# A change to a kernel

A Trainium2 kernel in raw Bass. Each change is traced through the code before it is run; then its result is given, and at the end why.

## The inputs

From the reference program:

~~~python
D_MODEL = 1024
BATCH = 1
SEQ = 512
DEPTH = 1
GRID_W = 64
CTX_LEN = 256
HEAD_DIM = 64
N_Q_HEADS = 8
N_KV_HEADS = 2
Q_PER_KV = N_Q_HEADS // N_KV_HEADS
ATTN_WIDTH = N_Q_HEADS * HEAD_DIM
KV_WIDTH = N_KV_HEADS * HEAD_DIM
WINDOW = 128
BLOCK = 128
ROPE_BASE = 10000.0
ROPE_PAIRS = HEAD_DIM // 4
CONV_WIDTH = D_MODEL // 2
CONV_K = 3
PEER_HEADS = 8
PEER_KEY_DIM = 256
PEER_N_KEYS = 128
PEER_N_EXPERTS = PEER_N_KEYS * PEER_N_KEYS
PEER_TOPK = 16
PEER_CHUNK = 128
N_MOD = 6
EPS = 1e-6
NEG_INF = -1e30
PROJ_SIZES = (ATTN_WIDTH, KV_WIDTH, KV_WIDTH, CONV_WIDTH, CONV_WIDTH, CONV_WIDTH, D_MODEL, D_MODEL)
PROJ_WIDTH = sum(PROJ_SIZES)
PROJ_SPLITS = tuple(int(s) for s in np.cumsum(PROJ_SIZES)[:-1])
KV_START = ATTN_WIDTH
KV_END = ATTN_WIDTH + 2 * KV_WIDTH
DEPTH_2 = 2
CHUNK = 64
N_MIXERS = 2
MLSTM_HEADS = 4
MLSTM_DK = 128
MLSTM_DV = 256
CONV_W = 4
POOL_WINDOWS = (2, 4, 8, 16)
POOL_GROUPS = 4
POOL_GW = D_MODEL // POOL_GROUPS
MEM_LEN = 256
XATTN_HEADS = 4
def setup_inputs(seed=0):
    out = dict(first_inputs(seed))
    for name, value in second_inputs(seed + 1).items():
        if name != "x":
            out[name + "_2"] = value
    return out
def setup_inputs(seed=0):
    import zlib
    import numpy as np
    out = dict(_drawn_inputs(seed))
    spreads = {}
    factors = {'attn_sink': 8.0,
     'final_g': 2.722,
     'mlstm_norm_g_2': 137.648,
     'pool_scale_2': 62.54,
     'mlp_b1_2': 8.0,
     'mlp_b2_2': 6.344}
    for name, (base, spread) in spreads.items():
        noise = np.random.default_rng([zlib.crc32(name.encode()), seed]).standard_normal(out[name].shape)
        drawn = base * np.exp(spread * noise) if base else spread * noise
        out[name] = jnp.asarray(drawn.astype(out[name].dtype))
    for name, factor in factors.items():
        out[name] = (out[name] * factor).astype(out[name].dtype)
    return out
~~~

## The kernel

This version passes the check below. Parts that the changes do not touch are left out, as marked.

~~~python
from contextlib import ExitStack
import concourse.bass as bass
from concourse import mybir
import numpy as np
ALU = mybir.AluOpType
ACT = mybir.ActivationFunctionType
AX = mybir.AxisListType
F32 = mybir.dt.float32
F32R = mybir.dt.float32r
U32 = mybir.dt.uint32
P = 128
D = 1024
KB = D // P
T = 512
TT = T // P
# ... lines 16 to 24 left out
HP = 16
KEYS = 128
PICKS = 128
UNIT = 32
NPICKS = T // P * PICKS
UNITS = NPICKS // UNIT
EARLY = NPICKS // 2
MEM_AT, MEM_EVERY = 96, 8
H = T // 2
# ... lines 34 to 47 left out
_CONST = {}
# ... lines 49 to 52 left out
    _CONST[_name] = (_at, _n)
# ... lines 54 to 89 left out
    for half in range(2):
# ... lines 91 to 102 left out
SECTIONS, DONE, NTILES = plan()
# ... lines 104 to 122 left out
def pick_ends():
    first, last = SECTIONS["lstm0"][0], SECTIONS["lstm1"][0]
    weights = {"lstm0": 1.7, "core0": 2.4, "lout0": 1.2, "xq0": 1.6, "xo0": 1.2, "mlp0": 0.95, "pool0": 2.0, "xq1": 1.7,
               "xo1": 1.2}
    names = list(weights) + ["lstm1"]
    length = {n: weights[a] for a, b in zip(names, names[1:]) for n in range(SECTIONS[a][0], SECTIONS[b][0])}
# ... lines 129 to 132 left out
    head = EARLY + 10
    ends, at = {first - 1: (EARLY, head)}, 0.0
    def by(at):
        return head + round((NPICKS - head) * at / total)
    for n in range(first, last):
# ... lines 138 to 140 left out
        at += gaps.get(n, 0)
        ends[n] = (end, by(at) if n in gaps else end)
    assert ends[last - 1][1] == NPICKS
    return ends
PICK_ENDS = pick_ends()
# ... lines 146 to 155 stand in the diff
        if p == EARLY:
            free.remove(7)
        if p == SPLIT_PICKS:
            for slot in (12, 13, 14, 15):
                free.remove(slot)
        if p in SLOT_OPENS:
            free.insert(0, SLOT_OPENS[p])
        slots.append(free.pop(0))
        free.append(slots[-1])
    before, uses, last = [], [], {}
    for p, slot in enumerate(slots):
        before.append(last.get(slot))
        uses.append(slots[:p + 1].count(slot))
        last[slot] = p
    return slots, before, uses
# ... lines 171 to 176 stand in the diff
LATE_UNITS = 14
TOP_AT = {u: 2 + 18 * (u - 1) if u < LATE_UNITS else EARLY + 1 + 11 * (u - LATE_UNITS) for u in range(1, UNITS)}
TOP_UNIT = {at: u for u, at in TOP_AT.items()}
N3 = 6
SEMAPHORES = (
# ... lines 182 to 186 left out
    "probs_ready", "turned_copied", "turned", "conv_split", "merge_split", "keys_in", "key_scores_copied",
    "key_scores", "split2", "tokens_turned", "tokens_copied", "picked", "gates_ready", "dotted", "gelu_ready", "weighed",
    "diagonal", "pick_used", "pick_added", "peer_copied", "peer_turned", "experts_in0", "experts_in1", "experts_in2",
# ... lines 190 to 198 left out
    "conv_in", "best_ready", "best_exp", "mem_in", "peer_added",
# ... lines 200 to 202 left out
def build(nc, a, out):
    ctx = ExitStack()
    with ctx:
# ... lines 206 to 208 left out
        def sem(name):
            return sems[name]
        w32 = sb("w32", [P, RING, 1024])
        split_slots_at = nc.sbuf_base
# ... lines 213 to 216 left out
        split_at = nc.sbuf_base
        xhi = sb("xhi", [P, KB, T], F32R)
# ... lines 219 to 224 stand in the diff
        vecs = sb("vecs", [P, NVEC])
        mod = sb("mod", [P, 48, 2])
        gain = sb("gain", [P, 3, KB])
        arena_at = nc.sbuf_base
# ... lines 229 to 235 stand in the diff
                                      for j, name in enumerate(("xhi_h", "xlo_h", "yhi_h", "ylo_h")))
        y_h = placed("y_h", [P, KB, H], split_at + 4 * 12288)
# ... lines 238 to 240 left out
        def const(name, rows=P):
            at, n = _CONST[name]
            return consts[0:rows, at:at + n]
# ... lines 244 to 248 left out
        ident, ones = const("ident"), const("ones")
        def ar(at, n):
            return arena[:, at:at + n]
        def tiles_of(at, *shape):
# ... lines 253 to 255 left out
            return ar(at, n).rearrange("p (" + " ".join(names) + ") -> p " + " ".join(names), **sizes)
        mod_w = tiles_of(0, 12, 1024)
        mod_pairs = [ar(0, 2048), ar(2048, 2048)] + [acc[:, 4 * j:4 * j + 4, :].rearrange("p k t -> p (k t)")
                                                     for j in range(2)]
        cond_rows = [acc[:, 4 * j:4 * j + 4, CT:2 * CT] for j in range(2)]
# ... lines 261 to 263 left out
        k_rope = ar(6144, T)
        k_ctx = ar(6656, CT)
        v_tok = tiles_of(6912, TT, P)
# ... lines 267 to 270 left out
        probsT = ar(11012, 640)
        sink8 = small[:, 60:68]
        scores_all = tiles_of(0, TT, HP, KEYS)
        flat_acc = acc[:, :, :].rearrange("p k t -> p (k t)")
# ... lines 275 to 284 stand in the diff
        bests = [[place[:, 32 * j:32 * j + 32] for j in range(4)] for place in (const("perm"), ar(12808, 128))]
        ranks = const("iota")[:, 0:TOPK], ar(12936, TOPK)
        shifts, totals = (small[:, 44:46], small[:, 52:54]), (small[:, 46:48], small[:, 54:56])
# ... lines 288 to 294 stand in the diff
            return place[:, half * T:(half + 1) * T]
        memT = flat_acc[:, 2048:4096].rearrange("p (k t) -> p k t", k=KB)
        mem_raw = flat_acc[:, 0:512].rearrange("p (a t) -> p a t", a=2)
        mv = tiles_of(8192, 2, D)
        mk = tiles_of(10240, KB, CT)
        wh = work[:, :, :].rearrange("p k t -> p (k t)")[:, 0:8 * H].rearrange("p (k t) -> p k t", k=8)
        acc_h = flat_acc[:, 0:KB * H].rearrange("p (k t) -> p k t", k=KB)
        lq, lk = tiles_of(0, 4, H), tiles_of(2048, 4, T)
        lv = tiles_of(4096, TT, D)
        row_sum = lk[:, :, H:T]
# ... lines 305 to 309 left out
        frow, mrow = const("cos", 4)[:, 0:H], const("sin", 4)[:, 0:H]
# ... lines 311 to 316 left out
        def unit(u):
            m, g, qt = u // 8, u // 4 % 2, u % 4
            return m, g, qt, max(0, qt - 1), min(TT - 1, qt + 1)
        def bank(b):
            return psum[:, b, :]
        def out_bank(o):
# ... lines 323 to 328 stand in the diff
            return 2 if 3 <= ni < 3 + N3 else 4
        def conv_out(i):
# ... lines 331 to 358 left out
        def free(ins, o):
            ins.then_inc(bank_free[OUT_BANK[o]], 1)
        def wait_read(eng, o, shift=0):
            eng.wait_ge(bank_free[OUT_BANK[o]], OUT_TURN[o] + 1 + shift)
        class Steps:
            def __init__(self, eng, name):
                self.eng, self.sem, self.n, self.turn = eng, sem(name), 0, 0
            def __call__(self, ins):
                ins.then_inc(self.sem, 1)
# ... lines 368 to 370 left out
        def mix_window(eng, step, k, half, pad, y, done):
            w = WINDOWS[k // 2]
            x, tail = xres[:, k, H * half:H * half + H], ptail[:, k, :]
            step(eng.tensor_tensor(pad[:, 0, 17:], x[:, 1:H], x[:, 0:H - 1], ALU.add))
            step(eng.tensor_tensor(pad[:, 0, 16:17], x[:, 0:1], tail[:, 15:16], ALU.add))
            step(eng.tensor_tensor(pad[:, 0, 1:16], tail[:, 1:16], tail[:, 0:15], ALU.add))
# ... lines 377 to 399 left out
        def _(sp):
# ... lines 401 to 403 left out
            sp.dma_start(acc[:, :, CT:2 * CT], conds.broadcast_to((P, 8, CT))).then_inc(sem("conds_in"), 16)
            sp.dma_start(acc[:, :, 0:CT], a["ctxT"].rearrange("(k p) t -> p k t", p=P)).then_inc(sem("ctx_in"), 16)
# ... lines 406 to 443 left out
        def _(pool):
# ... lines 445 to 447 left out
            def gather(p):
                if p % UNIT == 0:
                    pool.wait_ge(sem("picked"), p // UNIT + 1)
                slot, q = SLOT[p], SLOT_BEFORE[p]
# ... lines 452 to 458 stand in the diff
                    pool.wait_ge(sem("picked"), UNITS)
                elif q is not None:
                    slot_left(q)
                pool.indirect_dma_start(
                    out=slots[slot], out_offset=None, in_=a["experts"],
                    in_offset=bass.IndirectOffsetOnAxis(ap=indices[:, p:p + 1], axis=0),
                ).then_inc(sem(f"experts_in{slot}"), 16)
            def slot_left(q):
                if q % PICKS == PICKS - 1:
                    pool.wait_ge(sem("peer_turned"), 2 * (q // PICKS) + 2)
                elif on_dve(q):
                    pool.wait_ge(sem("pick_added"), ON_DVE[q] + 1)
                else:
                    pool.wait_ge(sem("pick_used"), ON_PE[q] + 1)
# ... lines 473 to 483 left out
        def _(pe):
# ... lines 485 to 504 left out
            XH, XL = (lambda k: xhi[:, k, :]), (lambda k: xlo[:, k, :])
            YH, YL = (lambda k: yhi[:, k, :]), (lambda k: ylo[:, k, :])
            CH, CL = (lambda k: yhi[:, k, 0:CT]), (lambda k: ylo[:, k, 0:CT])
            def linear(n, o, XH=XH, XL=XL, cols=T, ready=None):
                wait_tile(pe, n)
                wait_bank(pe, o)
                feature_product(out_bank(o)[:, 0:cols], n % RING, XH, XL, range(KB), ready=ready,
                                last_sem=tile_done)
            def linear_group(n, outs, ready, XH=XH, XL=XL, cols=T):
                for m, oo in enumerate(outs):
                    wait_tile(pe, n + m)
                    wait_bank(pe, oo)
                for k in range(KB):
                    pe.wait_ge(ready[0], ready[1] + k + 1)
                    for m, oo in enumerate(outs):
                        dst, s = out_bank(oo)[:, 0:cols], (n + m) % RING
                        if XL is None:
                            mm = pe.matmul(dst, w32[:, s, k * P:(k + 1) * P], XH(k), start=(k == 0),
                                           stop=(k == KB - 1))
                        else:
                            pe.matmul(dst, whi[:, s, k, :], XH(k), start=(k == 0), stop=False)
                            pe.matmul(dst, whi[:, s, k, :], XL(k), start=False, stop=False)
                            mm = pe.matmul(dst, wlo[:, s, k, :], XH(k), start=False, stop=(k == KB - 1))
                        if k == KB - 1:
                            mm.then_inc(tile_done, 1)
# ... lines 530 to 549 left out
            def norm_spread(ni, cols=T, to=None):
                pe.wait_ge(sem("root_ready"), ni + 1)
                spread(bank(to or norm_bank(ni) + 1), stats[ni % 2][:, 0:4], cols).then_inc(sem("inverse_spread"), 1)
# ... lines 553 to 651 left out
            for i in range(12):
                linear(SECTIONS[f"conv{i}"][0], conv_out(i))
                attn_slot(i)
            n, o = SECTIONS["gates"]
            for i in range(16):
                linear(n + i, o + 2 * i)
# ... lines 658 to 671 left out
            for m in range(KB):
                linear(n + m, o + m, ready=(sem("merge_split"), 0) if m == 0 else None)
            norm_sums(2)
            norm_spread(2)
            n, o = SECTIONS["pq"]
            def key_scores(m):
                wait_read(pe, SECTIONS["pq"][1] + m)
                if m == 0:
# ... lines 680 to 687 stand in the diff
                if t == 0:
                    pe.wait_ge(sem("ident_ready"), 1)
                for half in range(2):
                    i = 2 * t + half
                    if i >= 2:
                        pe.wait_ge(sem("tokens_copied"), i - 1)
                    for k in range(4):
                        dst = bank(4 + half)[:, k * P:(k + 1) * P]
# ... lines 696 to 726 stand in the diff
                    pe.wait_ge(sem("peer_added"), 8 * t)
                pe.wait_ge(sem("diagonal"), ON_PE[p] + 1)
                for half in range(2):
                    for q in (p - 1, p):
                        for r in range(2):
                            rows = slice(64 * r, 64 * r + 64)
                            to = 64 * (r ^ (q % 2))
                            mm = pe.matmul(psum[to:to + 64, 4 + 2 * r + half, :], diag(q)[rows, :],
                                           slots[SLOT[q]][rows, D + half * T:D + (half + 1) * T], start=(c == 1),
                                           stop=(c == PICKS - 1))
                        if half:
                            mm.then_inc(sem("pick_used"), 1)
            def turn_peer(t):
                if t >= TT // 2:
                    pe.wait_ge(sem("pick_added"), ON_DVE[PICKS * t + PICKS])
                    pe.wait_ge(sem("peer_copied"), 4 * t)
                for half in range(2):
                    if t < TT // 2:
                        pe.wait_ge(sem("peer_copied"), 2 * t + half + 1)
                    for k in range(4):
                        f = slice(k * P, (k + 1) * P)
                        if t < TT // 2:
                            mm = pe.transpose(bank(peer_bank(t) + half)[:, f], peer_tokens(t, 0, half)[:, f], ident)
                            continue
                        for r in range(2):
                            c = k * P + 64 * r
                            pe.matmul(bank(peer_bank(t) + half)[:, c:c + 64], peer_tokens(t, r, half)[:, f], const("pair"),
                                      start=True, stop=False)
                            mm = pe.matmul(bank(peer_bank(t) + half)[:, c:c + 64], row_sum[:, 2 * half + k // 2, k % 2 * P:k % 2 * P + P],
                                           ident[:, 64 * r:64 * r + 64], start=False, stop=True)
                    mm.then_inc(sem("peer_turned"), 1)
            def turn_copied(m, o, src, tiles, turned, at=4):
                wait_read(pe, o + m)
# ... lines 760 to 767 stand in the diff
                m, at = (p - MEM_AT) // MEM_EVERY, (p - MEM_AT) % MEM_EVERY
                if 0 <= m < 2 * KB and at == 0:
                    if m == 0:
                        pe.wait_ge(sem("mem_in"), 16)
                    linear(n + m, o + m, lambda k: memT[:, k, :], None, CT)
# ... lines 773 to 775 left out
            summed = EARLY
            def sum_picks(n, more=0):
                nonlocal summed
                while summed < min(picks_by(n) + more, picks_by(n, True)):
                    expert_sum(summed)
# ... lines 781 to 792 left out
            def half_linear(n, o, xs):
                linear(n, o, *xs, H)
                sum_picks(n)
            def half_linear_group(half, n, outs, ni):
                ready = (sem(f"split{ni}"), 0) if half else (sem("affine_done"), 8 * ni)
                linear_group(n, outs, ready, *x_of(half), H)
            def half_lstm_in(half):
# ... lines 800 to 810 left out
                for t in range(HT):
                    mm = pe.transpose(bank(side(half))[:, 4 * t:4 * t + 4], arow[:, t * P:(t + 1) * P],
                                      const("ident", 4)[:, 0:4])
# ... lines 814 to 1034 left out
            linear_group(n, range(o, o + 4), (sem(f"split{ni}"), 0))
# ... lines 1036 to 1055 left out
        def _(act):
            step = Steps(act, "act_step")
            def upper_after(n, turn=0):
                n += RING
                if n >= NTILES or direct(n):
                    return
                s = n % RING
                if n == DIRECT.stop:
                    act.wait_ge(sem("pick_used"), ON_PE[SPLIT_PICKS])
                    act.wait_ge(sem("pick_added"), ON_DVE[SPLIT_PICKS])
                act.wait_ge(w_loaded[s], turn * 64 + 16 * (n // RING + 1))
                if n >= RING:
                    act.wait_ge(tile_done, turn * 16 + (n + 1 - RING))
                act.activation(whi[:, s, :, :].rearrange("p k n -> p (k n)"), w32[:, s, :], ACT.Copy)\
                    .then_inc(sem("w_upper"), 1)
# ... lines 1071 to 1083 left out
            def affine(ni, scale, bias, dst, cols=T, last=None, between=None, order=range(KB), w=work):
                for i, k in enumerate(order):
# ... lines 1086 to 1088 left out
                    to = w[:, i % 2, 0:cols] if dst is None else dst(k)
# ... lines 1090 to 1099 left out
            act.activation(acc[:, :, CT:2 * CT], acc[:, :, CT:2 * CT], ACT.Silu).then_inc(sem("cond_ready"), 1)
# ... lines 1101 to 1111 left out
            def copy_product(dst, o, cols=T, func=ACT.Copy, **more):
                wait_product(act, o)
                free(act.activation(dst, out_bank(o)[:, 0:cols], func, **more), o)
# ... lines 1115 to 1144 left out
            act.activation(v_tok.rearrange("p t n -> p (t n)"), bank(7), ACT.Copy).then_inc(sem("values_copied"), 1)
# ... lines 1146 to 1156 left out
            def attn_copy(u):
# ... lines 1158 to 1162 left out
                act.activation(probsT[:, 0:w], wide(6, 640)[:, 0:w], ACT.Copy).then_inc(sem("turned_copied"), 1)
# ... lines 1164 to 1173 left out
            for i in range(12):
                if 1 <= i <= 8:
                    reload_mod_pair(7 + i)
                if i % 3 == 0:
# ... lines 1178 to 1180 left out
                    copy_product(cgate[:, c % 2, :], conv_out(i))
                attn_slot(i)
                upper_after(SECTIONS[f"conv{i}"][0])
            n, o = SECTIONS["gates"]
            for i in range(16):
                dst = acc[:, i // 2, :] if i % 2 == 0 else gv[:, i // 2, :]
                copy_product(dst, o + 2 * i, func=ACT.Sigmoid)
                attn_slot(12 + i)
                upper_after(n + i)
            for i in range(28, 34):
                attn_slot(i)
            for m in range(KB):
                upper_after(first_tile("branch") + m)
            squares(2, lambda k: xres[:, k, :], ready=lambda k: wait_read(act, SECTIONS["mix"][1] + k),
                    also=lambda k: upper_after(first_tile("mix") + k))
            root(2)
            act.wait_ge(sem("mod_ready"), 4)
            affine(2, lambda k: gain[:, 2, k:k + 1], lambda k: mod[:, 24 + k, 0:1], None)
            act.dma_start(sub_keys, a["keysT"]).then_inc(sem("keys_in"), 16)
# ... lines 1200 to 1206 stand in the diff
                    i = 2 * t + half
# ... lines 1208 to 1226 stand in the diff
                for h in range(2):
                    act.activation(best_e[:, 16 * h:16 * h + 16], best[:, 16 * h:16 * h + 16], ACT.Exp,
                                   bias=shifts[u // LATE_UNITS][:, h:h + 1],
                                   accum_out=totals[u // LATE_UNITS][:, h:h + 1])\
                        .then_inc(sem("best_exp"), 1)
            def expert_weight(p):
                c = p % (2 * UNIT)
                act.wait_ge(sem("dotted"), p + 1)
                act.activation(gelus[:, c:c + 1], inner[:, c:c + 1], ACT.Gelu).then_inc(sem("gelu_ready"), 1)
                if p % UNIT == 0:
                    act.wait_ge(sem("gates_ready"), p // UNIT + 1)
                act.wait_ge(sem("gelu_ready"), p + 1)
                act.activation(weights[:, c:c + 1], gelus[:, c:c + 1], ACT.Copy, scale=gates[:, p:p + 1])\
# ... lines 1240 to 1247 stand in the diff
                        .then_inc(sem("diagonal"), 1)
                if p - 7 in TOP_UNIT:
                    gates_exp(TOP_UNIT[p - 7])
            def peer_copy(t):
                act.wait_ge(sem("pick_used"), ON_PE[PICKS * (t + 1)])
                for r in range(1 if t < TT // 2 else 2):
                    for half in range(2):
                        src = bank(6 + half) if t < TT // 2 else bank(4 + 2 * r + half)
                        act.activation(peer_tokens(t, r, half), src, ACT.Copy).then_inc(sem("peer_copied"), 1)
            def turn_back(m, dst, tiles, turned, at=4):
                act.wait_ge(sem("values_turned"), turned + m + 1)
# ... lines 1259 to 1267 stand in the diff
                m, at = (p - MEM_AT) // MEM_EVERY, (p - MEM_AT) % MEM_EVERY
                if 0 <= m < 2 * KB and at == 2:
                    if m < KB:
                        copy_product(mk[:, m, :], o + m, CT)
                    else:
                        if m >= KB + 2:
                            act.wait_ge(sem("values_turned"), 2 + m - KB - 1)
                        copy_product(mem_raw[:, m % 2, :], o + m, CT)
                    upper_after(n + m)
                if KB <= m < 2 * KB and at == 6:
                    turn_back(m - KB, mv, CT // P, 2)
            weighted = EARLY
            def weigh_pick(count):
                nonlocal weighted
                for _ in range(count):
                    expert_weight(weighted)
# ... lines 1284 to 1292 left out
            def half_copy(dst, o, cols=H, func=ACT.Copy, **more):
                src = half_product(o)
                free(act.activation(dst, src[:, 0:cols], func, **more), o)
# ... lines 1296 to 1311 left out
            def half_lstm_in(half):
# ... lines 1313 to 1316 left out
                def ready(k):
                    if half == 0:
                        weigh_pick(2 if k == 0 else 1)
                    act.wait_ge(sem("peer_added"), added + k + 1)
# ... lines 1321 to 1500 left out
        def _(dve):
            step = Steps(dve, "dve_step")
            def lower_after(n, turn=0):
                n += RING
                if n >= NTILES or direct(n):
                    return
                s = n % RING
                dve.wait_ge(sem("w_upper"), turn * 16 + split_count(n))
                dve.tensor_tensor(wlo[:, s, :, :].rearrange("p k n -> p (k n)"), w32[:, s, :],
                                  whi[:, s, :, :].rearrange("p k n -> p (k n)").bitcast(F32), ALU.subtract)\
                    .then_inc(w_split, 1)
# ... lines 1512 to 1515 left out
            def add_square(ni, k, cols=T, w=work):
                dve.wait_ge(sem("squared"), 8 * ni + k + 1)
                if k:
                    dve.wait_ge(sem("summed"), 8 * ni + k)
                    ins = dve.tensor_tensor(w[:, 5, 0:cols], w[:, 5, 0:cols], w[:, k % 2, 0:cols], ALU.add)
                else:
                    ins = dve.tensor_copy(w[:, 5, 0:cols], w[:, k % 2, 0:cols])
                ins.then_inc(sem("summed"), 1)
# ... lines 1524 to 1632 left out
            for i in range(5):
                dst = k_rope if i == 0 else q_rope[:, i - 1, :]
                wait_read(dve, o + 1 + i)
                step(dve.tensor_tensor(work[:, 2, :], work[:, i % 2, :], const("cos"), ALU.mult))
                dve.wait_ge(sem("swapped"), i + 1)
                step(dve.tensor_tensor(work[:, 3, :], bank(6), const("sin"), ALU.mult))
                step.settle()
                dve.tensor_tensor(dst, work[:, 2, :], work[:, 3, :], ALU.add).then_inc(sem("rotated"), 1)
# ... lines 1641 to 1723 left out
            for i in range(12, 34):
                attn_slot(i)
                if i < 28:
                    lower_after(first_tile("gates") + i - 12)
            n, o = SECTIONS["branch"]
            for m in range(KB):
                for j, t in ((0, acc[:, m, :]), (1, gv[:, m, :])):
                    wait_read(dve, SECTIONS["gates"][1] + 4 * m + 2 * j)
                    wait_product(dve, o + 2 * m + j)
                    free(dve.tensor_tensor(t, out_bank(o + 2 * m + j), t, ALU.mult), o + 2 * m + j)
                    wait_read(dve, o + 2 * m + j)
                step(dve.tensor_tensor(acc[:, m, :], acc[:, m, :], gv[:, m, :], ALU.add))
                step.settle()
                split(acc[:, m, :], xhi[:, m, :], xlo[:, m, :], sem("merge_split"))
                lower_after(n + m)
            n, o = SECTIONS["mix"]
            for k in range(KB):
                wait_product(dve, o + k)
                free(dve.scalar_tensor_tensor(xres[:, k, :], out_bank(o + k), mod[:, 16 + k, 0:1], xres[:, k, :],
                                              ALU.mult, ALU.add), o + k)
                if k:
                    add_square(2, k - 1)
                    lower_after(n + k - 1)
            add_square(2, KB - 1)
            statistics(2, EPS)
            lower_after(n + KB - 1)
# ... lines 1750 to 1767 left out
            def top_keys(u, pair):
                t, first = u // 4, 4 * (u % 4) + 2 * pair
                c = slice(32 * pair, 32 * pair + 32)
                dve.wait_ge(sem("key_scores_copied"), first + 2 if t == 0 else HP)
                top16(top_v[:, c].rearrange("p (h r) -> p h r", h=2),
                      top_i[:, c].bitcast(U32).rearrange("p (h r) -> p h r", h=2), 2, scores_all[:, t, first:first + 2, :])
                step(dve.tensor_copy(top_f[:, c], top_i[:, c].bitcast(U32)))
                step.settle()
            def top_pairs(u, h):
                best, best_pos, _, _ = bests[u // LATE_UNITS]
# ... lines 1778 to 1784 stand in the diff
                step.settle()
                top16(best[:, c].unsqueeze(1), best_pos[:, c].bitcast(U32).unsqueeze(1), 1, cand.unsqueeze(1))
# ... lines 1787 to 1789 left out
            def pick_experts(u, s):
# ... lines 1791 to 1809 left out
                step(dve.tensor_reduce(top_v[:, 32 * s:32 * s + 32], look3, AX.X, ALU.add))
                step.settle()
                if s:
                    step(dve.scalar_tensor_tensor(top_v[:, 0:32], top_v[:, 0:32], float(KEYS), top_v[:, 32:64],
                                                  ALU.mult, ALU.add))
                    step.settle()
                    dve.tensor_copy(indices[:, UNIT * u:UNIT * u + UNIT], top_v[:, 0:32]).then_inc(sem("picked"), 1)
            def pick_gates(u):
                best_e, best_sum = bests[u // LATE_UNITS][3], totals[u // LATE_UNITS]
                dve.wait_ge(sem("best_exp"), 2 * u + 2)
                step(dve.reciprocal(best_sum, best_sum))
                step.settle()
                dve.tensor_tensor(gates[:, UNIT * u:UNIT * u + UNIT].rearrange("p (h k) -> p h k", h=heads),
                                  best_e.rearrange("p (h k) -> p h k", h=heads),
                                  best_sum.unsqueeze(2).broadcast_to((P, heads, TOPK)), ALU.mult)\
                    .then_inc(sem("gates_ready"), 1)
                dve.wait_ge(sem("gates_ready"), u + 1)
            def expert_dot(p):
                c = p % (2 * UNIT)
# ... lines 1829 to 1842 stand in the diff
                        for part in range(2):
                            if p - at == ((0, 2, 4, 6, 8, 10) if u < LATE_UNITS else (0, 1, 3, 4, 6, 7))[2 * i + part]:
                                work_on(u, part)
                    if p - at == (12 if u < LATE_UNITS else 10):
                        pick_gates(u)
# ... lines 1848 to 1861 stand in the diff
                    if k % 4 == 0:
                        dve.wait_ge(sem("peer_turned"), 2 * t + k // 4 + 1)
                    x = xres[:, k, t * P:(t + 1) * P]
                    dve.scalar_tensor_tensor(x, bank(peer_bank(t) + k // 4)[:, (k % 4) * P:(k % 4 + 1) * P],
                                             mod[:, 40 + k, 0:1], x, ALU.mult, ALU.add)\
                        .then_inc(sem("peer_added"), 1)
            dve.tensor_copy(identr, ident).then_inc(sem("ident_ready"), 1)
            n = first_tile("pq")
            for m in range(5):
# ... lines 1871 to 1888 stand in the diff
                    lower_after(first_tile("memk") + m)
                if p == PICKS + 1:
# ... lines 1891 to 1893 left out
            dotted = EARLY
            def dot_pick(count):
                nonlocal dotted
                for _ in range(count):
                    expert_dot(dotted)
# ... lines 1899 to 1912 left out
            def half_residual(half, ni, n, o):
                cols = slice(H * half, H * half + H)
                for k in range(KB):
                    src = half_product(o + k)
                    free(dve.scalar_tensor_tensor(acc_h[:, k, :], xres[:, k, cols], ALPHA, src[:, 0:H], ALU.mult,
                                                  ALU.add), o + k)
                    wait_read(dve, o + k)
                    add_value(ni, k, acc_h[:, k, :], wh)
                    if k:
                        add_square(ni, k - 1, H, wh)
                        lower_after(n + k - 1)
# ... lines 1924 to 1927 left out
            def half_post_norm(half, ni, n):
# ... lines 1929 to 1932 left out
                lower_after(n)
# ... lines 1934 to 1963 left out
            def half_lstm_in(half):
# ... lines 1965 to 1985 left out
                for m in range(8):
# ... lines 1987 to 1997 left out
                    for tap in (1, 2, 3):
                        ins = dve.scalar_tensor_tensor(y, lraw[:, m % 2, tap:tap + H], vec("mconv", 8 * tap + m), y,
# ... lines 2000 to 2003 left out
                        else:
                            ins.then_inc(sem("lconv_done"), 1)
# ... lines 2006 to 2037 left out
            def half_lstm_core(half):
# ... lines 2039 to 2063 left out
                for h in range(4):
# ... lines 2065 to 2067 left out
                    def decay_arg(st):
# ... lines 2069 to 2071 left out
                        dve.tensor_scalar(wh[:, 2 + i % 2, c], bank(side(half))[:, c], acol[:, 4 * st + h:4 * st + h + 1], 0.0,
                                          ALU.add, ALU.min).then_inc(sem("decay_arg"), 1)
                    decay_arg(0)
                    for st in range(sts):
# ... lines 2076 to 2085 left out
                        ins = dve.scalar_tensor_tensor(wh[:, 4 + st, c], scores[:, c], 128 ** -0.5,
# ... lines 2087 to 2093 left out
                        if st >= HT * half:
                            d = slice(s_cols(half, st), s_cols(half, st) + P)
                            ins = dve.tensor_tensor(wh[:, 4 + st, d], wh[:, 4 + st, d], const("utri"), ALU.mult)
                        else:
                            ins = dve.tensor_copy(wh[:, 2 + i % 2, 0:1], wh[:, 2 + i % 2, 0:1])
                        ins.then_inc(sem("lstm_weighted"), 1)
# ... lines 2100 to 2239 left out
            def half_pool(half):
# ... lines 2241 to 2243 left out
                for k in range(KB):
                    half_wait_read(o + k)
                    dve.scalar_tensor_tensor(acc_h[:, k, :], xres[:, k, cols], ALPHA, acc_h[:, k, :], ALU.mult,
                                             ALU.add).then_inc(sem("pool_added"), 1)
# ... lines 2248 to 2312 left out
    parts = {"ident": np.eye(P), "ones": np.ones((P, P)), "iota": np.tile(np.arange(P), (P, 1))}
# ... lines 2314 to 2322 left out
    before = np.where(r[None, :] >= r[:, None], 0.0, NEG)
    after = np.where(r[None, :] <= r[:, None], 0.0, NEG)
# ... lines 2325 to 2369 left out
    for half in range(2):
# ... lines 2371 to 2412 left out
~~~

## The check

Each version is built for the chip and then run in the instruction-level simulator with its race detector on. The run must end, and the outputs must be finite and agree with the reference within bounds. A version can fail by a data race, a semaphore race, a deadlock, NaN or inf, wrong values, a read of memory that it has not written, or a refusal by the build. The simulator fills memory that was never written with NaN and refuses most reads of bytes that still belong to an earlier tile.

## Change 1, to the kernel above

~~~diff
--- before.py
+++ after.py
@@ -146,10 +146,15 @@
 def picks_by(n, gap=False):
     return PICK_ENDS[n][gap] if n in PICK_ENDS else EARLY if n < SECTIONS["lstm0"][0] else NPICKS
 FIRST_PICKS, SPLIT_PICKS = 72, 474
+QUERY_PICKS = 18
+SUMMED_BY = {9: 3, 10: 5, 11: 8, 12: 10, 13: 13, 14: 15, 15: 18}
+SLOTS_OPEN = QUERY_PICKS + 4
 SLOT_OPENS = {228: 6, 300: 9}
 def slot_uses():
-    free, slots = [4, 5, 7, 8, 10, 11, 0, 1, 2, 3, 12, 13, 14, 15], []
+    free, slots = [4, 5, 7, 8, 10, 11], []
     for p in range(NPICKS):
+        if p == SLOTS_OPEN:
+            free = [0, 1, 2, 3, 12, 13, 14, 15] + free
         if p == FIRST_PICKS:
             for slot in (10, 11):
                 free.remove(slot)
@@ -171,6 +176,8 @@
 SLOT, SLOT_BEFORE, SLOT_USES = slot_uses()
 ADD_LAG = 3
 def on_dve(p):
+    if p < QUERY_PICKS:
+        return p >= 0 and p % 2 == 1
     return 336 <= p < 462 and p // 2 % 2 == 1 and p % PICKS < PICKS - 4
 ON_PE = [sum(not on_dve(q) for q in range(p)) for p in range(NPICKS + 1)]
 ON_DVE = [p - ON_PE[p] for p in range(NPICKS + 1)]
@@ -219,6 +226,7 @@
         xlo = sb("xlo", [P, KB, T], F32R)
         yhi = sb("yhi", [P, KB, T], F32R)
         ylo = sb("ylo", [P, KB, T], F32R)
+        acc_at = nc.sbuf_base
         acc = sb("acc", [P, KB, T])
         work = sb("work", [P, 8, T])
         consts = sb("consts", [P, NCONST])
@@ -229,7 +237,7 @@
         arena = sb("arena", [P, ARENA])
         def placed(name, shape, at, dt=F32):
             return nc.alloc_sbuf_tensor_at(name, shape, dt, offset=at)
-        identr = placed("identr", [P, P], arena_at + 4 * 8192, F32R)[:, :]
+        identr = placed("identr", [P, P], acc_at + 4 * 1536, F32R)[:, :]
         split_slots = placed("split_slots", [P, 4, 2 * D], split_slots_at)
         slots_all = placed("slots", [P, 8, 2 * D], split_at)
         xhi_h, xlo_h, yhi_h, ylo_h = (placed(name, [P, KB, H], split_at + 4 * (8192 + 2048 * j), F32R)
@@ -275,10 +283,11 @@
         sub_keys = flat_acc[:, 2048:4096].rearrange("p (h n) -> p h n", h=HP)
         cands, looks = (flat_acc[:, 1024:1536], ar(1024, 512)), (flat_acc[:, 1536:2048], ar(1536, 512))
         tokens = work[:, :, :].rearrange("p k t -> p (k t)").rearrange("p (t d) -> p t d", t=TT)
-        diags = [flat_acc[:, 512:768].rearrange("p (a n) -> p a n", a=2),
+        query_sum = ar(12288, D)
+        diags = [flat_acc[:, 1664:1920].rearrange("p (a n) -> p a n", a=2),
                  consts[:, _CONST["perm"][0]:_CONST["perm"][0] + 256].rearrange("p (a n) -> p a n", a=4)]
         def diag(p):
-            return diags[0][:, p % 2, :] if p < EARLY else diags[1][:, ON_PE[p] % 4, :]
+            return diags[0][:, ON_PE[p] % 2, :] if p < EARLY else diags[1][:, ON_PE[p] % 4, :]
         spare = const("band")
         top_v, top_i, top_f = (spare[:, 64 * j:64 * j + 64] for j in range(3))
         inner, gelus, weights = (spare[:, 192 + 64 * j:256 + 64 * j] for j in range(3))
@@ -288,7 +297,7 @@
         indices = const("cos").bitcast(U32)
         gates = const("sin")
         slots = [slots_all[:, j, :] for j in range(6)] + [flat_acc[:, 2048:4096]] + [slots_all[:, j, :] for j in (6, 7)]
-        slots += [ar(6144, 2 * D), ar(8320, 2 * D), ar(8320 + 2 * D, 2 * D)]
+        slots += [ar(6144, 2 * D), ar(8192, 2 * D), ar(8192 + 2 * D, 2 * D)]
         slots += [split_slots[:, j, :] for j in range(4)]
         def peer_tokens(t, r, half):
             place = slots[SLOT[PICKS * t + PICKS - 1]][:, r * D:(r + 1) * D]
@@ -323,6 +332,8 @@
             return bank(OUT_BANK[o])
         def side(half):
             return 2 if half == 0 else 4
+        def key_bank(m):
+            return 6 if m < 8 else 4
         def peer_bank(t):
             return 2 if t in (1, 2) else 6
         def norm_bank(ni):
@@ -452,7 +463,7 @@
                 if q is None and (slot < 4 or slot >= 12):
                     pool.wait_ge(tile_done, n)
                 elif q is None and slot == 10:
-                    pool.wait_ge(sem("tokens_copied"), 2 * TT)
+                    pool.wait_ge(sem("tokens_copied"), 2)
                 elif q is None and slot == 6:
                     pool.wait_ge(tile_done, SECTIONS["lstm0"][0])
                 elif q is None and slot == 9:
@@ -680,8 +691,10 @@
                     pe.wait_ge(sem("keys_in"), 16)
                 if m:
                     pe.wait_ge(sem("key_scores_copied"), m)
+                if m == 8:
+                    pe.wait_ge(sem("tokens_copied"), 2 * TT)
                 for t in range(TT):
-                    mm = pe.matmul(bank(6)[:, t * P:(t + 1) * P], acc[:, m % 2, t * P:(t + 1) * P], sub_keys[:, m, :],
+                    mm = pe.matmul(bank(key_bank(m))[:, t * P:(t + 1) * P], acc[:, m % 2, t * P:(t + 1) * P], sub_keys[:, m, :],
                                    start=True, stop=True)
                 mm.then_inc(sem("key_scores"), 1)
             def turn_tokens(t):
@@ -696,31 +709,28 @@
                         pe.matmul(dst, xhi[:, 4 * half + k, t * P:(t + 1) * P], identr, start=True, stop=False)
                         mm = pe.matmul(dst, xlo[:, 4 * half + k, t * P:(t + 1) * P], identr, start=False, stop=True)
                     mm.then_inc(sem("tokens_turned"), 1)
-            linear_group(n, range(o, o + 4), (sem("split2"), 0))
-            for m in range(3):
-                key_scores(m)
-            for m in range(4, HP):
-                linear(n + m, o + m)
-                key_scores(m - 1)
-                if m < 8:
-                    turn_tokens(m - 4)
-            key_scores(HP - 1)
             def expert_sum(p):
                 if p >= EARLY:
                     if p % 2 and not on_dve(p):
                         expert_pair(p)
                     return
                 t, c = p // PICKS, p % PICKS
-                if c == 0:
-                    pe.wait_ge(sem("peer_added"), 8 * t) if t else pe.wait_ge(sem("tokens_copied"), 2 * TT)
+                if on_dve(p):
+                    return
+                if c == 0 and t:
+                    pe.wait_ge(sem("peer_added"), 8 * t)
                 if p == 0:
-                    pe.wait_ge(sem("key_scores_copied"), HP)
-                pe.wait_ge(sem("diagonal"), p + 1)
+                    pe.wait_ge(sem("key_scores_copied"), 8)
+                pe.wait_ge(sem("diagonal"), ON_PE[p] + 1)
                 v = slots[SLOT[p]][:, D:2 * D]
                 for half in range(2):
                     mm = pe.matmul(bank(6 + half), diag(p), v[:, half * T:(half + 1) * T], start=(c == 0),
                                    stop=(c == PICKS - 1))
                 mm.then_inc(sem("pick_used"), 1)
+            def add_query_sum():
+                pe.wait_ge(sem("pick_added"), ON_DVE[QUERY_PICKS])
+                for half in range(2):
+                    pe.matmul(bank(6 + half), ident, query_sum[:, half * T:(half + 1) * T], start=False, stop=False)
             def expert_pair(p):
                 t, c = p // PICKS, p % PICKS
                 if c == 1 and peer_bank(t - 1) == 6:
@@ -760,8 +770,21 @@
                 if m >= 2:
                     pe.wait_ge(sem("values_copied"), turned + m - 1)
                 turn_values(src[:, m % 2, :], tiles, bank(at + m % 2))
+            linear_group(n, range(o, o + 4), (sem("split2"), 0))
+            for m in range(3):
+                key_scores(m)
+            for m in range(4, HP):
+                linear(n + m, o + m)
+                key_scores(m - 1)
+                if m < 8:
+                    turn_tokens(m - 4)
+                for p in range(SUMMED_BY.get(m - 1, 0), SUMMED_BY.get(m, 0)):
+                    expert_sum(p)
+            key_scores(HP - 1)
             n, o = SECTIONS["memk"]
-            for p in range(EARLY):
+            for p in range(QUERY_PICKS, EARLY):
+                if p == QUERY_PICKS + 6:
+                    add_query_sum()
                 expert_sum(p)
                 if p % PICKS == PICKS - 1:
                     turn_peer(p // PICKS)
@@ -1200,7 +1223,7 @@
             n, o = SECTIONS["pq"]
             def scores_copy(m):
                 act.wait_ge(sem("key_scores"), m + 1)
-                act.activation(scores_all[:, :, m, :], bank(6).rearrange("p (t n) -> p t n", t=TT), ACT.Copy)\
+                act.activation(scores_all[:, :, m, :], bank(key_bank(m)).rearrange("p (t n) -> p t n", t=TT), ACT.Copy)\
                     .then_inc(sem("key_scores_copied"), 1)
             def tokens_copy(t):
                 for half in range(2):
@@ -1208,19 +1231,6 @@
                     act.wait_ge(sem("tokens_turned"), i + 1)
                     act.activation(tokens[:, t, half * T:(half + 1) * T], bank(4 + half), ACT.Copy)\
                         .then_inc(sem("tokens_copied"), 1)
-            act.wait_ge(sem("split2"), 8)
-            for m in range(HP):
-                if m >= 2:
-                    act.wait_ge(sem("key_scores"), m - 1)
-                copy_product(acc[:, m % 2, :], o + m)
-                if m:
-                    scores_copy(m - 1)
-                if 5 <= m < 9:
-                    tokens_copy(m - 5)
-                upper_after(n + m)
-            scores_copy(HP - 1)
-            act.wait_ge(sem("key_scores"), HP)
-            act.dma_start(memT, a["memT"].rearrange("(k p) t -> p k t", p=P)).then_inc(sem("mem_in"), 16)
             def gates_exp(u):
                 best, _, _, best_e = bests[u // LATE_UNITS]
                 act.wait_ge(sem("best_ready"), u + 1)
@@ -1240,8 +1250,8 @@
                     .then_inc(sem("weighed"), 1)
                 if not on_dve(p):
                     act.wait_ge(sem("weighed"), p + 1)
-                    if 2 <= p < EARLY:
-                        act.wait_ge(sem("pick_used"), p - 1)
+                    if p < EARLY and ON_PE[p] >= 2:
+                        act.wait_ge(sem("pick_used"), ON_PE[p] - 1)
                     elif p >= EARLY + 4:
                         act.wait_ge(sem("pick_used"), ON_PE[p] - 3)
                     act.activation(diag(p), ident if p < EARLY else const("pair"), ACT.Copy, scale=weights[:, c:c + 1])\
@@ -1259,9 +1269,26 @@
                 act.activation(dst[:, :, m * P:(m + 1) * P],
                                bank(at + m % 2)[:, 0:tiles * P].rearrange("p (t n) -> p t n", t=tiles), ACT.Copy)\
                     .then_inc(sem("values_copied"), 1)
+            n, o = SECTIONS["pq"]
+            act.wait_ge(sem("split2"), 8)
+            for m in range(HP):
+                if m >= 2:
+                    act.wait_ge(sem("key_scores"), m - 1)
+                copy_product(acc[:, m % 2, :], o + m)
+                if m:
+                    scores_copy(m - 1)
+                if 5 <= m < 9:
+                    tokens_copy(m - 5)
+                upper_after(n + m)
+                if m == 7:
+                    gates_exp(0)
+                for p in range(SUMMED_BY.get(m - 1, 0), SUMMED_BY.get(m, 0)):
+                    expert_weight(p)
+            scores_copy(HP - 1)
+            act.wait_ge(sem("key_scores"), HP)
+            act.dma_start(memT, a["memT"].rearrange("(k p) t -> p k t", p=P)).then_inc(sem("mem_in"), 16)
             n, o = SECTIONS["memk"]
-            gates_exp(0)
-            for p in range(EARLY):
+            for p in range(QUERY_PICKS, EARLY):
                 expert_weight(p)
                 if p % PICKS == PICKS - 1:
                     peer_copy(p // PICKS)
@@ -1778,7 +1805,7 @@
                 cand = cands[u // LATE_UNITS][:, 256 * h:256 * h + 256]
                 c = slice(16 * h, 16 * h + 16)
                 if u == LATE_UNITS and h == 0:
-                    dve.wait_ge(sem("pick_used"), EARLY)
+                    dve.wait_ge(sem("pick_used"), ON_PE[EARLY])
                 step(dve.tensor_tensor(cand.rearrange("p (a b) -> p a b", a=TOPK),
                                        v[:, h, 0, :].unsqueeze(2).broadcast_to((P, TOPK, TOPK)),
                                        v[:, h, 1, :].unsqueeze(1).broadcast_to((P, TOPK, TOPK)), ALU.add))
@@ -1829,14 +1856,16 @@
                 dve.wait_ge(sem(f"experts_in{SLOT[p]}"), 16 * SLOT_USES[p])
                 u = slots[SLOT[p]][:, 0:D]
                 if p == 0:
-                    dve.wait_ge(sem("tokens_copied"), 2 * TT)
+                    dve.wait_ge(sem("tokens_copied"), 2)
                 else:
                     dve.wait_ge(sem("dotted"), p)
                 if p >= 2 * UNIT:
                     dve.wait_ge(sem("gelu_ready"), p - 2 * UNIT + 1)
                 dve.scalar_tensor_tensor(u, u, 1.0, tokens[:, p // PICKS, :], ALU.mult, ALU.mult,
                                          accum_out=inner[:, c:c + 1]).then_inc(sem("dotted"), 1)
-                if p >= EARLY and on_dve(p - ADD_LAG):
+                if p == QUERY_PICKS:
+                    dve.wait_ge(sem("tokens_copied"), 2 * TT)
+                if on_dve(p - ADD_LAG):
                     add_row(p - ADD_LAG)
                 for u, at in TOP_AT.items():
                     for i, work_on in enumerate((top_keys, top_pairs, pick_experts)):
@@ -1848,14 +1877,15 @@
             def add_row(p):
                 c = p % (2 * UNIT)
                 row = slots[SLOT[p]][:, D:2 * D].rearrange("p (a n) -> p a n", n=H)
+                to = query_sum.rearrange("p (a n) -> p a n", n=H) if p < QUERY_PICKS else row_sum
                 dve.wait_ge(sem("weighed"), p + 1)
                 if not any(on_dve(q) for q in range(p - p % PICKS, p)):
                     if p >= 3 * PICKS:
                         dve.wait_ge(sem("peer_turned"), 6)
-                    ins = dve.tensor_scalar(row_sum, row, weights[:, c:c + 1], None, ALU.mult)
+                    ins = dve.tensor_scalar(to, row, weights[:, c:c + 1], None, ALU.mult)
                 else:
                     dve.wait_ge(sem("pick_added"), ON_DVE[p])
-                    ins = dve.scalar_tensor_tensor(row_sum, row, weights[:, c:c + 1], row_sum, ALU.mult, ALU.add)
+                    ins = dve.scalar_tensor_tensor(to, row, weights[:, c:c + 1], to, ALU.mult, ALU.add)
                 ins.then_inc(sem("pick_added"), 1)
             def add_peer(t):
                 for k in range(KB):
@@ -1871,18 +1901,20 @@
                 lower_after(n + m)
             top_keys(0, 0)
             top_keys(0, 1)
-            lower_after(n + 5)
-            lower_after(n + 6)
             top_pairs(0, 0)
             top_pairs(0, 1)
-            lower_after(n + 7)
-            lower_after(n + 8)
+            lower_after(n + 5)
             pick_experts(0, 0)
             pick_experts(0, 1)
-            for m in range(9, 16):
+            lower_after(n + 6)
+            lower_after(n + 7)
+            pick_gates(0)
+            lower_after(n + 8)
+            for m in range(9, HP):
+                for p in range(SUMMED_BY.get(m - 1, 0), SUMMED_BY[m]):
+                    expert_dot(p)
                 lower_after(n + m)
-            pick_gates(0)
-            for p in range(EARLY):
+            for p in range(QUERY_PICKS, EARLY):
                 expert_dot(p)
                 m, at = (p - MEM_AT) // MEM_EVERY, (p - MEM_AT) % MEM_EVERY
                 if 0 <= m < 2 * KB and at == 4:
~~~

### Trace

1. The diff, hunk by hunk.
- Constants: `QUERY_PICKS = 18`, `SUMMED_BY`, `SLOTS_OPEN = 22`. `slot_uses` starts with six slots [4,5,7,8,10,11] and opens the other eight at pick 22.
- `on_dve`: odd picks below 18 go to VectorE.
- `acc_at` is recorded. `identr` moves from arena column 8192 to acc column 1536.
- `query_sum = ar(12288, D)`. `diags[0]` moves from flat_acc 512:768 to 1664:1920, indexed by `ON_PE[p] % 2`.
- Slots 10 and 11 become ar 8192 and 10240.
- `key_bank`: bank 6 for m < 8, else bank 4.
- Gather, slot 10: the wait drops from `tokens_copied` 8 to 2.
- PE: `key_scores` gets a wait at m == 8, `expert_sum` skips VectorE picks, `add_query_sum` is new, and the query loop moves down with picks inside.
- ACT: `scores_copy` takes the bank from `key_bank`, the diagonal wait changes, and the query loop moves with `gates_exp(0)` and picks.
- DVE: `pick_used` wait, `tokens_copied` waits, `add_row` target, and reordered `top_*`, `pick_experts`, `pick_gates`, dots.

2. Slots. Picks 0..5 take 4,5,7,8,10,11, and pick 6 reuses slot 4. Slots 4 and 5 begin 8192 floats past `split_at`, which is yhi; 7 and 8 lie in ylo; the query product reads xhi and xlo. Pick 6 waits for `pick_used` 1 (pick 0), pick 7 for `pick_added` 1 (pick 1), pick 21 for an earlier slot's user. Pick 22 opens slot 0 behind `tile_done`. No slot is used twice without its wait.

3. Does the interleaving deadlock? At m = 9 PE does `linear`, `key_scores(8)`, then `expert_sum` 0..2. `key_scores(8)` needs `tokens_copied` 8, which ACT posts at m = 8. `expert_sum(0)` needs `key_scores_copied` 8, posted by `scores_copy(7)` at ACT m = 8, and `diagonal` 1. ACT at m = 9 copies product 9, runs `scores_copy(8)`, then weighs picks 0..2 once DVE has dotted them; DVE dots before `lower_after(n + 9)`. `pick_gates(0)` needs `best_exp` 2 from `gates_exp(0)` at ACT m = 7, which needs `best_ready` from `top_pairs(0, 1)`; those precede `lower_after(n + 5)`. In the middle, dot 8 (m = 12) calls `add_row(5)`, needing `weighed` 6, and ACT weighed 5 at m = 11. Last, dot 16 (m = 15) calls `add_row(13)`, weighed at m = 14. No cycle appears.

4. Counts. Picks 0..17 give nine PE picks and nine VectorE picks. `diagonal` rises once per PE pick, so `ON_PE[p] + 1` matches. PE pick 4 has ON_PE = 2, so ACT waits for `pick_used` 1, which is pick 0, the last user of that diagonal half. `pick_used` over the early half now totals ON_PE[256], and DVE's wait uses that. `add_row(17)` comes at dot 20; PE waits for `pick_added` 9 at pick 24, which ACT and DVE can reach. Consistent.

5. `query_sum` covers ar 12288:13312. Late `bests` at 12808 and `ranks` at 12936 lie within it. The late bests are first written for unit 14 at pick 257, after the sum has been read at PE pick 24; the `pick_used` ON_PE[EARLY] wait stands before the late pair step. The printed lines do not show where the late ranks are filled, so that point stays open. Slots 10 and 11 now end at 12288, exactly where `query_sum` starts.

6. Bank use: `expert_sum(0)` starts in banks 6 and 7 after `key_scores_copied` 8, so bank 6 has been emptied; from m = 8 the scores go to bank 4 after all tokens were copied out of it. That move is ordered.

7. Who else owns acc columns 1536:1920? The unchanged line reads `cands, looks = (flat_acc[:, 1024:1536], ar(1024, 512)), (flat_acc[:, 1536:2048], ar(1536, 512))`. So `looks[0]` is flat_acc 1536:2048, the early units' look buffer. `identr` now occupies 1536:1664 and `diags[0]` 1664:1920, both wholly inside it. Before, `identr` was in the arena and the diagonals at 512:768.

8. Is that buffer filled that far? `pick_experts` runs `step(dve.tensor_reduce(top_v[:, 32 * s:32 * s + 32], look3, AX.X, ALU.add))`. It yields 32 values per partition, and with TOPK = 16 ranks per pick `look3` is 32 × 16 = 512 elements, the full width of `looks[0]`. The lines that build `look3` are left out; the name and the width of 512 match `looks`.

9. Is a `looks[0]` write ordered against the `identr` readers? DVE issues `pick_experts(0, 0)` right after `lower_after(n + 5)`, which waits on `w_upper`, and ACT reaches that after product 5. At that point PE has finished `linear(n + 5)`, and still has `key_scores(4)`, `turn_tokens(1)`, and at m = 6 and 7 `turn_tokens(2)` and `(3)`. `turn_tokens` has `pe.matmul(dst, xhi[...], identr, ...)` with no wait on `pick_experts`, and the printed DVE lines wait on no `tokens_turned`. `dve.wait_ge(sem("tokens_copied"), 2)` comes later, at dot 0, and covers tile 0 only. The Trainium skill's overview says engines run in parallel and order only through semaphores, so a DVE write and PE reads of 1536:1664 are unordered.

10. The diagonals have the same trouble afterwards. Unit 1 starts at pick 2 (`TOP_AT[1] = 2`), with `pick_experts` at dots 10 and 12. ACT writes `diag(p)` at 1664:1920 for pick 8 or 10 about then, and PE reads it. Those waits are `pick_used` and `diagonal`, none of which DVE takes before writing its look values. A pick's diagonal can be overwritten between the ACT write and the PE matmul.

11. Weighing. Steps 2 to 4 and 6 close on printed waits. Steps 7 to 10 show one SBUF range with two live owners on different engines, and no semaphore between them. The values would also be wrong when the overwrite comes first, but the race detector reports the unordered access before the outputs are compared. The remaining doubt is the hidden body of `pick_experts`. The forecast is a data race, first on `identr` between DVE and PE during the query section.

Verdict before the run: it fails with a data race (chance of passing: 10 in 100).

### Result

The version failed with a data race.

~~~text
RaceCondition: Single-core race (core 0)
WRITE(acc) without proper synchronization with prior op READ(identr_49) which is PE instruction #1971, but this WRITE is only synchronized with PE instructions through #1955.
Prior Instruction I-4716 :  PE Matmult out=[dt.float32@psum_set+2944:[[4096, 128], [1, 128]]] in=[dt.float32r@identr_49_set:[[128, 128], [1, 128]], dt.float32r@xlo_set+3712:[[4096, 128], [1, 128]]] start_tensor_calc=False stop_tensor_calc=True tile_size=(128, 128) tile_position=(0, 0)  update:S[tokens_turned]++1
Current Instruction I-21082 : DVE TensorTensor wait:S[dve_step]>=265 out=[dt.float32@acc_set+1536:[[4096, 128], [1, 512]]] in=[dt.float32@consts_set+704:[[2176, 128], [1, 32], [0, 16]], dt.float32@consts_set+384:[[2176, 128], [0, 32], [1, 16]]] op=AluOpType.is_equal  update:S[dve_step]++1
~~~

## Trying a fix

Steps 7 to 9 found this fault. The current write, `acc_set+1536` with 512 columns and `is_equal`, is `looks[0]`. The prior op, PE #1971, reads `identr_49` there inside `turn_tokens`, while DVE is synchronized only through #1955. Step 10 extends it to `diags[0]`.

~~~diff
--- before.py
+++ after.py
@@ -282,5 +282,5 @@
         flat_acc = acc[:, :, :].rearrange("p k t -> p (k t)")
         sub_keys = flat_acc[:, 2048:4096].rearrange("p (h n) -> p h n", h=HP)
-        cands, looks = (flat_acc[:, 1024:1536], ar(1024, 512)), (flat_acc[:, 1536:2048], ar(1536, 512))
+        cands, looks = (flat_acc[:, 1024:1536], ar(1024, 512)), (flat_acc[:, 1024:1536], ar(1536, 512))
         tokens = work[:, :, :].rearrange("p k t -> p (k t)").rearrange("p (t d) -> p t d", t=TT)
         query_sum = ar(12288, D)
~~~

Early looks leave columns 1536:1920 to `identr` and `diags[0]`, so both races lose their overlap. They share 1024:1536 with the early candidates, which DVE has finished with before each look, in program order with settles. The risk is a left-out line of `pick_experts` that still needs candidates, or late ranks filled inside `query_sum` before its rows are added. The first seems unlikely, the second remains open. Chance of passing: 77 in 100.

The patched version passed the check.

The run confirms that moving early `looks[0]` off 1536:1920 cures the fault in the simulator (not run on a chip), with no wait added. It gives up separate early buffers: `cands[0]` and `looks[0]` now share 1024:1536, both written by DVE. That the candidates are dead by then rested on left-out lines of `pick_experts` and `top16`; the pass bears this out in the simulator only. The `diags[0]` overlap goes with the same line and was not run alone.

## Why change 1 failed

Where two engines use the same columns for different values, semaphore waits, directly or through a chain, must order the new owner's first write after the old owner's last access; otherwise the columns must be disjoint. The rule comes from the message and the code. Before the change `identr` lay in the arena and the diagonals in 512:768, both clear of the early looks. The Trainium skill's architecture overview calls unsynchronized access to the same memory a real hazard, so a chip could read a damaged identity (not run).

The trace in hindsight. The trace's forecast was right. Steps 7 to 9 decided it, naming buffer, engines and `turn_tokens(1)`. Step 9 is false in "still has `key_scores(4)`": ACT runs `scores_copy(4)`, which waits for `key_scores` 5, before `upper_after(n + 5)`. Step 5 is false in "first written for unit 14 at pick 257": 257 starts `top_keys`; `top_pairs` writes bests at offset 3, pick 260. Its conclusion stands. Step 8 rested on left-out lines of `pick_experts`; the message's 32 by 16 write settles that width. Step 10's diagonal overlap is a second hazard that no run reported; the patched version lacks it, because the early looks no longer reach 1664:1920. Step 5's doubt about late ranks is settled only for the simulator, since the patched version keeps `query_sum`.

To carry over. When a change moves a buffer into a shared region, or moves work on such a region in time, list every alias of those columns, the unchanged ones too. Check that each owner's first write is ordered after the previous owner's last read or write.
